# A change to a kernel

A Trainium2 kernel in raw Bass. Each change is traced through the code before it is run; then its result is given, and at the end why.

## The inputs

From the reference program:

~~~python
D_MODEL = 1024
BATCH = 1
SEQ = 512
DEPTH = 1
DEC_BATCH = 8
DEC_SEQ = 4
PAST_LEN = 2048
PAGE_SIZE = 128
HEAD_DIM = 64
N_MLSTM_HEADS = 8
N_NSA_HEADS = 8
N_KV_HEADS = 2
GQ = N_NSA_HEADS // N_KV_HEADS
MLSTM_W = N_MLSTM_HEADS * HEAD_DIM
NSA_W = N_NSA_HEADS * HEAD_DIM
MIX_WIDTH = MLSTM_W + NSA_W
KV_W = N_KV_HEADS * HEAD_DIM
MLSTM_CHUNK = 64
MLSTM_CONV = 4
CMP_BLOCK = 32
SEL_BLOCK = 64
SEL_TOPK = 16
WINDOW = 512
NSA_QBLOCK = 64
N_BUCKETS = 32
MAX_DISTANCE = 128
D_FF = 2688
FFN_CONV = 3
ALPHA = (2.0 * DEPTH) ** 0.25
BETA = (8.0 * DEPTH) ** -0.25
LN_EPS = 1e-5
IN_SIZES = (2 * MLSTM_W, MLSTM_W, MLSTM_W, N_MLSTM_HEADS, N_MLSTM_HEADS,
            NSA_W, KV_W, KV_W, KV_W, KV_W, KV_W, KV_W, 3 * N_NSA_HEADS)
IN_WIDTH = sum(IN_SIZES)
kernel_name = "hymba_mlstm_nsa_convffn_decode_step"
~~~

The reference program's inputs, by name, type and shape:

~~~text
x_prompt: float32 [1, 512, 1024]
x_sample: float32 [8, 4, 1024]
cache_nsa_kv: float32 [160, 128, 4, 2, 64]
cache_win_kv: float32 [8, 512, 2, 2, 64]
state_mlstm_c: float32 [8, 8, 64, 64]
state_mlstm_n: float32 [8, 8, 64]
state_mlstm_m: float32 [8, 8]
state_mlstm_conv: float32 [8, 3, 1024]
state_ffn_conv: float32 [8, 2, 5376]
page_table: int32 [8, 16]
w_in: float32 [1024, 3368]
b_in: float32 [3368]
mlstm_conv_w: float32 [4, 1024]
mlstm_conv_b: float32 [1024]
mlstm_norm_w: float32 [512]
nsa_pool_w: float32 [2, 32, 2]
rel_bias: float32 [32, 8]
w_out: float32 [1024, 1024]
ln1_w: float32 [1024]
ln1_b: float32 [1024]
w_up: float32 [1024, 5376]
b_up: float32 [5376]
ffn_conv_w: float32 [3, 5376]
ffn_conv_b: float32 [5376]
w_down: float32 [2688, 1024]
b_down: float32 [1024]
ln2_w: float32 [1024]
ln2_b: float32 [1024]
~~~

## The kernel

This version passes the check below. Parts that the changes do not touch are left out, as marked.

~~~python
import math
from contextlib import ExitStack
import numpy as np
import concourse.bass as bass
from concourse import mybir
F32 = mybir.dt.float32
F32R = mybir.dt.float32r
I32 = mybir.dt.int32
ALU = mybir.AluOpType
ACT = mybir.ActivationFunctionType
AX = mybir.AxisListType.X
D = 1024
KD = D // 128
T = 512
QT = T // 128
NB, TS = 8, 4
# ... lines 17 to 19 left out
NT = T + NS
HALF = T // 2
H, HD = 8, 64
NG, GQ = 2, 4
ZT = 27
UP = 42
FT = UP // 2
DOWN_PARTS = 3
KP = FT // DOWN_PARTS
RING = 4
# ... lines 30 to 36 left out
PAIRS, LAG = QT * 2 * GQ, 2
# ... lines 38 to 48 left out
Z_SK, Z_WK, Z_SV, Z_WV, Z_CK, Z_CV = 5, 6, 7, 8, 9, 10
Z_MQ, Z_MK, Z_MO, Z_MV = 11, 15, 19, 23
G_I, G_F, G_N = 0, 32, 64
def table(*widths):
    at, n = {}, 0
    for name, w in widths:
        at[name] = (n, w)
# ... lines 56 to 157 left out
    for n, at in enumerate(places):
# ... lines 159 to 163 left out
def layer(nc, a):
    with ExitStack() as ctx:
        def sb(name, shape, dt=F32):
            return ctx.enter_context(nc.sbuf_tensor(name, shape, dt))
        def sem(name):
            return ctx.enter_context(nc.semaphore(name))
# ... lines 170 to 177 left out
        with ExitStack() as scope:
            xt_r, zt_r, wring_r, whi, mixt_r, arena_r = (
                scope.enter_context(nc.sbuf_tensor(*t)) for t in large("_r", F32R))
        xt, zt, wring, whi_f, mixt, arena = (sb(*t) for t in large("", F32))
        raw_lo, work = xt_r, xt[:, :, :].rearrange("p k c -> p (k c)")
# ... lines 183 to 208 left out
        q4 = [ctx.enter_context(nc.psum_tensor(f"q{i}", [128, 2, 512], F32)) for i in range(4)]
        bank = [q4[i // 2][:, i % 2, :] for i in range(8)]
# ... lines 211 to 216 left out
        def vec(name, i, p0=0, p1=128):
            n = COL[name][0] + i
            return col[p0:p1, n:n + 1]
# ... lines 220 to 233 left out
        ctv = smem[:, 0:2048].rearrange("p (c n) -> p c n", c=4)
# ... lines 235 to 278 left out
        scaled = [spare[:, 600 * n:600 * n + NT] for n in range(2)]
# ... lines 280 to 306 left out
        st = sm[:, 40:56]
        gr = sm[:, 56:64]
        def wide(t, n=KD):
# ... lines 310 to 316 stand in the diff
        def f_hi_of(i):
            if i < KD:
                return mixt_r[:, i, :]
# ... lines 320 to 322 left out
        w_hi, w_lo = sem("w_hi"), sem("w_lo")
        x_hi, x_lo, m_hi, m_lo = sem("x_hi"), sem("x_lo"), sem("m_hi"), sem("m_lo")
        f_hi, f_lo = sem("f_hi"), sem("f_lo")
        w_land = [sem(f"w_land{i}") for i in range(RING)]
        w_used = sem("w_used")
# ... lines 328 to 336 left out
        gl_set, ml_rc, ml_r, ml_d, ml_s, ml_x, ml_w, ml_a = (sem(n) for n in (
            "gl_set", "ml_rc", "ml_r", "ml_d", "ml_s", "ml_x", "ml_w", "ml_a"))
        ml_st, ml_ce, ml_v, ml_cb, ml_n, ml_wv = (sem(n) for n in ("ml_st", "ml_ce", "ml_v", "ml_cb", "ml_n", "ml_wv"))
        ml_sd, ml_hn, ml_t, ml_mx = (sem(n) for n in ("ml_sd", "ml_hn", "ml_t", "ml_mx"))
        sd_in, sd_pe, sd_dve, sd_x, sd_e, sd_at = (sem(n) for n in ("sd_in", "sd_pe", "sd_dve", "sd_x", "sd_e", "sd_at"))
        sd_int, sd_iv, sd_hn, sd_vx, sd_u, sd_cn = (sem(n) for n in ("sd_int", "sd_iv", "sd_hn", "sd_vx", "sd_u", "sd_cn"))
        sd_end, sd_qz, sd_qm, sd_sc, sd_cm = (sem(n) for n in ("sd_end", "sd_qz", "sd_qm", "sd_sc", "sd_cm"))
        np_kv, np_kvs, np_cs, np_cx, np_ce, np_ct = (sem(n) for n in ("np_kv", "np_kvs", "np_cs", "np_cx", "np_ce", "np_ct"))
        np_cv = sem("np_cv")
        np_s, np_x, np_e, np_t, np_te, np_o = (sem(n) for n in ("np_s", "np_x", "np_e", "np_t", "np_te", "np_o"))
        np_p, np_cp = sem("np_p"), sem("np_cp")
        np_pv = sem("np_pv")
        tb_rest = sem("tb_rest")
        st_cp, st_n, st_cs = sem("st_cp"), sem("st_n"), sem("st_cs")
        np_mx = sem("np_mx")
# ... lines 352 to 354 left out
        rw_hi, rw_lo, rw_u = sem("rw_hi"), sem("rw_lo"), sem("rw_u")
# ... lines 356 to 382 left out
        def step(eng, which, ins):
            s = {"dve": dve_step, "act": act_step, "pool": pool_step, "pe": pe_step}[which]
            count[which] += 1
            ins.then_inc(s, 1)
            eng.wait_ge(s, count[which])
        def landed(eng, i):
            eng.wait_ge(w_land[i % RING], 16 * (i // RING + 1))
        def by_sequence(buf, n, width):
            at = buf.shape[2] - NB * width
            return buf[:, n % buf.shape[1], at:at + NB * width].rearrange("p (b t) -> p b t", b=NB)
        def bc(ap, n):
            return ap.unsqueeze(len(ap.shape)).broadcast_to(list(ap.shape) + [n])
        ITEMS = [(a["w_in"], n, 1024) for n in range(ZT)] + [(a["w_out"], n, 1024) for n in range(KD)] \
            + [(a["w_up"], n, 1024) for n in range(UP)] \
            + [(a["w_down"], n, KP * 128) for n in range(KD * DOWN_PARTS)]
        I_OUT, I_UP, I_DOWN = ZT, ZT + KD, ZT + KD + UP
        def high(eng, out, src):
            return eng.activation(out, src, ACT.Copy)
        def low(eng, out, src, hi):
# ... lines 402 to 408 stand in the diff
        def split_lo(dve, i):
            dve.wait_ge(w_hi, i + 1)
# ... lines 411 to 416 stand in the diff
            return [a["pool"][bass.DynSlice(page, 1), :, :].rearrange("a p c -> (a p) c") for page in ids]
        def ring_item(g, i, k):
# ... lines 419 to 462 left out
        def stream_values(eng, kind, g, c):
            rows = page_rows(kind, PAGES * SG * g + c, PAGES, SG)
            home, land, _, behind = values_home(g, c)
# ... lines 466 to 489 left out
        def _(sp):
            def load_weights(i):
                if i >= RING:
                    sp.wait_ge(w_used, i - RING + 1)
                w, n, width = ITEMS[i]
                sp.dma_start(wring[:, i % RING, 0:width], w[n]).then_inc(w_land[i % RING], 16)
# ... lines 496 to 515 left out
            for n in range(ZT):
# ... lines 517 to 520 left out
                if n == Z_CV + 2:
                    sp.wait_ge(z_dve, Z_CV)
# ... lines 523 to 533 left out
            sp.dma_start(ctv, a["ct"]).then_inc(sd_in, 16)
            sp.dma_start(ntv, a["nt"]).then_inc(sd_in, 16)
            sp.wait_ge(w_used, ZT)
            for i in range(I_OUT, I_OUT + RING):
                load_weights(i)
            sp.wait_ge(np_mx, QT)
            sp.dma_start(n0, a["n0"]).then_inc(sd_in, 16)
            sp.wait_ge(ml_ce, QT)
            sp.dma_start(a["out_c_p"], carried[:, QT % 2]).then_inc(st_cp, 16)
            sp.wait_ge(ml_mx, 4)
# ... lines 544 to 549 left out
            sp.wait_ge(sd_end, 2)
# ... lines 551 to 553 left out
            sp.dma_start(a["out_c_s"], ctv).then_inc(st_cs, 16)
# ... lines 555 to 573 left out
        def _(pool):
# ... lines 575 to 594 left out
            for s in range(4):
                for q in range(2):
                    pool.tensor_copy(by_block(rows[64 * q:64 * q + 8, s]),
                                     bc(by_head(ident[0:8, 0:8])[:, q], 128)).then_inc(ml_rc, 1)
# ... lines 599 to 610 left out
            pool.wait_ge(w_used, ZT)
# ... lines 612 to 615 left out
            pool.wait_ge(tok_k_ev, 2 * (QT + 1))
# ... lines 617 to 621 left out
            pool.wait_ge(np_pv, PAIRS)
# ... lines 623 to 626 left out
            for t in range(4):
                c3 = ctv[:, t, :].rearrange("p (b e) -> p b e", b=NB)
                pool.tensor_tensor(c3, c3, bc(scb[:, 8 * t:8 * t + 8], HD), ALU.mult).then_inc(sd_cm, 1)
            pool.wait_ge(sd_end, 2)
# ... lines 631 to 638 left out
        def _(act):
            def link(ins):
                step(act, "act", ins)
            act.dma_start(col[:, :], a["cols"]).then_inc(consts, 16)
            def x_high(k):
                act.wait_ge(xin[k // 2], 16)
                high(act, arena_hi[:, k, :], xt[:, k, :]).then_inc(x_hi, 1)
# ... lines 646 to 657 left out
            def conv_rows(m):
# ... lines 659 to 668 left out
                act.activation(us[:, :, 3:7], q4[n % 2][:, 1, HALF:HALF + NS].rearrange("p (b t) -> p b t", b=NB),
                               ACT.Identity, bias=vec("b_in", n)).then_inc(z_act, 1)
            def sigmoid_rows(n):
# ... lines 672 to 677 left out
                act.activation(dst[:, T:NT], src[:, 1, HALF:HALF + NS], ACT.Sigmoid, bias=b).then_inc(z_act, 1)
# ... lines 679 to 764 left out
            for n in range(ZT):
# ... lines 766 to 768 left out
                else:
                    act.wait_ge(w_used, n + 1)
# ... lines 771 to 814 left out
            def probs(m):
                w, slot = 128 * (m // 8) + 128, m % 3
                act.wait_ge(np_x, m + 1)
# ... lines 818 to 821 left out
            def probs_t(m):
                w = 128 * (m // 8) + 128
                if m >= 2:
                    act.wait_ge(np_pv, m - 1)
                for g in range(NG):
                    act.wait_ge(np_t, NG * m + g + 1)
                    act.activation(ptb[:, m % 2, g, 0:w], bank[4 + g][:, 0:w], ACT.Copy).then_inc(np_te, 1)
            for m in range(PAIRS + LAG):
                i, c = m // 8, m % 8
                if m == 0:
                    for n in range(QT + 1):
# ... lines 833 to 836 left out
                if 2 < m < 4 * QT + 2 and m % 4 == 3:
# ... lines 838 to 841 left out
                if m < PAIRS:
                    probs(m)
                if m < PAIRS and c == 5:
# ... lines 845 to 857 stand in the diff
            act.activation(s32[:, 64:96], s32[:, 32:64], ACT.Exp).then_inc(sd_e, 1)
            act.wait_ge(sd_pe, 5)
# ... lines 860 to 868 stand in the diff
                shift = norm_rows[n][0]
                act.activation(shift[:, 0:T].rearrange("p (c t) -> p c t", c=2), q4[2][:, :, 0:HALF], ACT.Copy, scale=float(KD))
                act.activation(shift[:, T:NT], q4[2][:, 1, HALF:HALF + NS], ACT.Copy, scale=float(KD)).then_inc(ln_act, 1)
# ... lines 872 to 876 left out
            def raw_high(m):
                act.activation(raw_hi[:, m, 0:NT], xt[:, m, :], ACT.Identity, scale=vec("ln1_w", m)).then_inc(rw_hi, 1)
# ... lines 879 to 881 left out
            for m in range(KD):
                if m == 1:
                    shifted(0)
                    squared(0, 0)
# ... lines 886 to 893 stand in the diff
            act.wait_ge(st_n, 16)
            act.wait_ge(prep, 5)
# ... lines 896 to 899 left out
            def gated_hi(i):
                act.wait_ge(f_done, i + 1)
                high(act, f_hi_of(i), zt[:, i, :]).then_inc(f_hi, 1)
            for n in range(UP):
# ... lines 904 to 925 left out
                act.activation(tf[:, n % 4, 0:560], u[:, 0:560], ACT.Identity, bias=vec("fconv_b", n),
                               scale=vec("fconv_w", n)).then_inc(f_one, 1)
# ... lines 928 to 947 left out
            act.activation(mean[:, T:NT], q4[2][:, 1, HALF:HALF + NS], ACT.Copy).then_inc(ln_act, 1)
# ... lines 949 to 958 left out
            for m in range(KD):
                act.wait_ge(ln_u, m + 1)
                act.activation(xt[:, m, :], xt[:, m, :], ACT.Identity, bias=vec("ln2_b", m),
                               scale=vec("ln2_w", m)).then_inc(ln_y, 1)
        @block.vector
        def _(dve):
            def link(ins):
                step(dve, "dve", ins)
            def x_low(k):
                dve.wait_ge(x_hi, k + 1)
                low(dve, xt_lo[:, k, :], xt[:, k, :], arena_hi[:, k, :]).then_inc(x_lo, 1)
# ... lines 970 to 990 left out
            def rows_out(n):
                dve.wait_ge(w_used, n + 1)
# ... lines 993 to 997 left out
            def gates_in():
                dve.wait_ge(w_used, Z_G + 1)
# ... lines 1000 to 1032 left out
            def table_rows():
                dve.wait_ge(nd_pe, 1)
                dve.tensor_tensor(ohp[0:8, NREL:2 * NREL].rearrange("p (c n) -> p c n", c=2),
                                  ohp[0:8, NREL:2 * NREL].rearrange("p (c n) -> p c n", c=2),
                                  q4[3][0:8, :, 0:NREL // 2], ALU.add).then_inc(rel_sb, 1)
# ... lines 1038 to 1080 left out
            def past_scores(g, u):
# ... lines 1082 to 1086 left out
                ins = dve.tensor_scalar(score[:, g, 512 * u:512 * u + n], t[:, 0:n], biasw[:, 100:101], None,
                                        ALU.add)
                if n < 512:
                    ins = dve.tensor_tensor(score[:, g, 1920:2048], t[:, n:512], biasw[:, 384:512], ALU.add)
                ins.then_inc(nd_se, 1)
# ... lines 1092 to 1198 left out
            def cmp_scores(i):
# ... lines 1200 to 1211 left out
                dve.tensor_tensor(v, v, bc(cmx, n), ALU.subtract).then_inc(np_cx, 1)
            def cmp_probs(i):
# ... lines 1214 to 1219 left out
                dve.tensor_tensor(v, v, bc(gsc, 4 * i + 4), ALU.mult).then_inc(np_cp, 1)
            def logits(m):
# ... lines 1222 to 1224 left out
                if m >= 3:
                    dve.wait_ge(np_t, NG * (m - 2))
                for g in range(NG):
                    ins = dve.tensor_tensor_reduce(out=pb[:, slot, g, 0:w], in0=bank[g][:, 0:w],
# ... lines 1229 to 1231 left out
                dve.tensor_scalar(mxs[:, 4 + slot, :], mxs[:, slot, :], -1.0, None, ALU.mult).then_inc(np_x, 1)
            def gated(m):
                i, k, j, slot = m // 8, m // 4 % 2, m % 4, m % 3
                dve.wait_ge(np_e, NG * m + 2)
# ... lines 1236 to 1240 left out
            def mixed(i):
                dve.wait_ge(np_pv, 8 * i + 8)
                dve.tensor_copy(mixt[:, 4:8, 128 * i:128 * i + 128],
                                bank[6].rearrange("p (j t) -> p j t", j=4)).then_inc(np_mx, 1)
# ... lines 1245 to 1263 left out
            def products(c):
                dve.wait_ge(ml_s, c + 1)
# ... lines 1266 to 1268 left out
            def divided(c):
# ... lines 1270 to 1281 left out
                ins = dve.tensor_tensor(hv, num[:, :, :, 0:HD], bc(r, HD), ALU.mult)
                if c == 0:
                    ins.then_inc(ml_cb, 1)
# ... lines 1285 to 1297 left out
            for q in range(2):
                p = slice(64 * q, 64 * q + 64)
                ins = dve.tensor_copy(rescale[p].rearrange("p (c t) -> p c t", t=4),
# ... lines 1301 to 1306 left out
            for m in range(PAIRS + 2):
# ... lines 1308 to 1317 left out
                if m == 2:
                    dve.wait_ge(np_kv, 1)
                    dve.tensor_tensor(vblk, bank[7][:, 0:HD].unsqueeze(1).broadcast_to([128, H, HD]),
                                      bc(k128("hblk"), HD), ALU.mult).then_inc(np_kvs, 1)
                if m < PAIRS and c == 4:
                    cmp_scores(i)
                if m < PAIRS and c == 6:
                    cmp_probs(i)
                if 2 <= m < 4 * QT + 2:
                    mlstm[(m - 2) % 4]((m - 2) // 4)
                if 6 <= m < 4 * QT + 6 and m % 4 == 2:
# ... lines 1329 to 1343 stand in the diff
            dve.tensor_copy(qm[:, :, :, 0:TS], zt[:, Z_MQ:Z_MQ + 4, T:NT].rearrange("p t (b q) -> p t b q", b=NB)) \
                .then_inc(sd_qm, 1)
            F_, G_, M_, MT, X1, X3, X4, XN, WI, WKE, SCE, EM, DN, QN, T1, VS = (s(c) for c in range(16))
# ... lines 1347 to 1351 left out
            dve.tensor_tensor(g3, bc(G_, 32), ident[0:32, 0:32].unsqueeze(1).broadcast_to([32, 8, 32]),
# ... lines 1353 to 1359 left out
            dve.tensor_tensor(w3, w3, bc(M_, 32), ALU.subtract).then_inc(sd_x, 1)
# ... lines 1361 to 1374 left out
            dve.tensor_tensor(wks.rearrange("p (h d) -> p h d", h=H), tk[0:32, QT, :].rearrange("p (h d) -> p h d", h=H),
                              bc(WKE, HD), ALU.mult).then_inc(sd_dve, 1)
            dve.wait_ge(sd_dve, 4)
            def expand(h):
                if h >= 4:
                    dve.wait_ge(sd_u, h - 3)
                dve.tensor_tensor(vexp[:, h % 4, :].rearrange("p (b e) -> p b e", b=NB),
                                  wvs[:, HD * h:HD * h + HD].unsqueeze(1).broadcast_to([32, NB, HD]),
                                  bc(k32("bm"), HD), ALU.mult).then_inc(sd_vx, 1)
            dve.tensor_reduce(DN, aa.rearrange("p (h s) -> p h s", h=H), AX, ALU.add)
            q8 = tmp[:, 0, :].rearrange("p (h b) -> p h b", h=H)
            link(dve.tensor_tensor(q8, bank[5][0:32, 256:320].rearrange("p (h b) -> p h b", h=H),
                                   k32("bm").unsqueeze(1).broadcast_to([32, 8, 8]), ALU.mult))
# ... lines 1388 to 1406 stand in the diff
            link(dve.tensor_tensor(hcs, inter, bank[6][0:32, :].rearrange("p (h d) -> p h d", h=H), ALU.add))
            dve.wait_ge(sd_dve, 5)
# ... lines 1409 to 1412 left out
            link(dve.tensor_tensor(hcs, hcs, bc(T1, HD), ALU.mult))
            link(dve.tensor_reduce(T1, hcs, AX, ALU.add))
            link(dve.scalar_tensor_tensor(out=hcs, in0=bc(T1, HD), scalar=-1.0 / HD, in1=hcs,
# ... lines 1416 to 1419 left out
            for c in range(2):
                p = slice(64 * c, 64 * c + 64)
# ... lines 1422 to 1426 left out
            dve.tensor_tensor(hcs, hcs, bc(VS, HD), ALU.mult).then_inc(sd_hn, 1)
            dve.wait_ge(sd_pe, 9)
            for t in range(4):
                last = dve.scalar_tensor_tensor(out=mixt[:, t, T:NT], in0=bank[4][:, 32 * t:32 * t + 32],
# ... lines 1431 to 1438 stand in the diff
            n3 = n0.rearrange("p (h d) -> p h d", h=H)
            link(dve.tensor_tensor(n3, n3, bc(sc8[:, :], HD), ALU.mult))
            dve.wait_ge(sd_pe, 8)
            dve.tensor_tensor(n3, n3, bank[5][0:8, :].rearrange("p (h d) -> p h d", h=H), ALU.add).then_inc(sd_end, 1)
            def state_added(t):
                dve.wait_ge(sd_cm, t + 1)
                dve.wait_ge(sd_u, 2 * t + 2)
                dve.tensor_tensor(ctv[:, t, :], ctv[:, t, :], bank[6 + t % 2], ALU.add).then_inc(sd_cn, 1)
            def residual(base, m):
# ... lines 1448 to 1454 left out
                else:
                    link(dve.tensor_tensor(t, raw_lo[:, m, 0:NT].bitcast(F32), raw_hi[:, m, 0:NT].bitcast(F32), ALU.add))
                    link(dve.tensor_tensor(t, t, rstd, ALU.mult))
                    link(dve.scalar_tensor_tensor(out=t, in0=mean, scalar=vec("ln1_w", m), in1=t, op0=ALU.mult,
                                                  op1=ALU.subtract))
                    link(dve.tensor_scalar(t, t, -ALPHA, var[:, m:m + 1], ALU.mult, ALU.add))
                    if m >= 1:
                        link(dve.tensor_tensor(t, t, norm_rows[1][0], ALU.subtract))
# ... lines 1463 to 1469 stand in the diff
                                             op0=ALU.mult, op1=ALU.add).then_inc(ln_d, 1)
                else:
                    dve.tensor_tensor(t2, t2, p[:, :, 0:HALF], ALU.add)
                    dve.tensor_tensor(t[:, T:NT], t[:, T:NT], p[:, 1, HALF:HALF + NS], ALU.add).then_inc(ln_d, 1)
# ... lines 1474 to 1487 left out
            def raw_low(m):
                dve.wait_ge(rw_hi, m + 1 if m == 0 else m + 2)
                dve.scalar_tensor_tensor(out=raw_lo[:, m, 0:NT], in0=xt[:, m, :], scalar=vec("ln1_w", m),
                                         in1=raw_hi[:, m, 0:NT].bitcast(F32), op0=ALU.mult,
                                         op1=ALU.subtract).then_inc(rw_lo, 1)
# ... lines 1493 to 1497 left out
            def inverse(n):
# ... lines 1499 to 1503 left out
                dg = scaled[0]
                dve.tensor_tensor(by_block(dg[:, 0:T]), ident.unsqueeze(1).broadcast_to([128, 4, 128]),
                                  bc(tok5[:, 0:4], 128), ALU.mult)
                dve.tensor_tensor(dg[:, T:NT], ident[:, 128 - NS:128], tok5[:, 4:5].broadcast_to([128, NS]),
                                  ALU.mult).then_inc(ln_dve, 1)
            for m in range(KD):
                if m == 1:
# ... lines 1511 to 1513 left out
                    for c, name in ((NT, "ln1_w"), (NT + 1, "ln1_b")):
                        low(dve, raw_lo[:, :, c], col[:, COL[name][0]:COL[name][0] + KD], raw_hi[:, :, c])
# ... lines 1516 to 1522 stand in the diff
                    state_added(0)
                    state_added(1)
# ... lines 1525 to 1530 left out
            def gated_lo(i):
                dve.wait_ge(f_hi, i + 1)
                low(dve, zt_lo[:, i, :], zt[:, i, :], f_hi_of(i)).then_inc(f_lo, 1)
            def gate(i):
                dve.wait_ge(f_gelu, i + 1)
                dve.wait_ge(f_conv, 2 * i + 2)
                t1, t2 = tf[:, 2 * i % 4, :], tf[:, (2 * i + 1) % 4, :]
                s1, s2 = (by_sequence(tf, n, 6)[:, :, 0:TS] for n in (2 * i, 2 * i + 1))
                dve.tensor_tensor(zt[:, i, 0:T], t1[:, 0:T], t2[:, 0:T], ALU.mult)
# ... lines 1540 to 1546 stand in the diff
                if n >= 2:
                    dve.wait_ge(f_u, n - 1)
                c1 = p[:, 1, HALF + NS:HALF + NS + 1]
                dve.tensor_scalar(rowsum[:, n % 2:n % 2 + 1], p[:, 1, HALF + NS + 1:HALF + NS + 2], vec("b_up", n), None,
                                  ALU.add)
                dve.scalar_tensor_tensor(out=t[:, 0:T].rearrange("p (c t) -> p c t", c=2),
                                         in0=mean[:, 0:T].rearrange("p (c t) -> p c t", c=2), scalar=c1,
                                         in1=p[:, :, 0:HALF], op0=ALU.mult, op1=ALU.subtract)
                link(dve.scalar_tensor_tensor(out=t[:, T:NT], in0=mean[:, T:NT], scalar=c1,
                                              in1=p[:, 1, HALF:HALF + NS], op0=ALU.mult, op1=ALU.subtract))
# ... lines 1557 to 1616 left out
        def _(pe):
            def project(out, first, parts, hi, lo, kt, split=None, between=(), width=NT):
                for c in range(parts):
                    i = first + c
                    pe.wait_ge(w_lo, i + 1)
                    for k in range(kt):
                        kk = c * kt + k
                        if split is not None:
                            pe.wait_ge(split, kk + 1)
                        wh = whi[:, i % 2, 128 * k:128 * k + 128]
                        wl = wring_r[:, i % RING, 128 * k:128 * k + 128]
                        end = kk == parts * kt - 1
                        for n, (w, x) in enumerate(((wh, hi(kk)), (wh, lo(kk)), (wl, hi(kk)))):
                            pe.matmul(out[:, 0, 0:HALF], w, x[:, 0:HALF], start=(kk == 0 and n == 0),
                                      stop=(end and n == 2))
                            mm = pe.matmul(out[:, 1, 0:width - HALF], w, x[:, HALF:width],
                                           start=(kk == 0 and n == 0), stop=(end and n == 2))
                        if k == kt - 1:
                            mm.then_inc(w_used, 1)
                        for at, what, args in between:
                            if at == kk:
                                what(*args)
            def by_k(t):
                return lambda k: t[:, k, :]
# ... lines 1641 to 1741 left out
            def importance_t(p):
# ... lines 1743 to 1745 left out
                pe.wait_ge(nc_p, NG * (p + 1))
# ... lines 1747 to 1761 left out
            def outputs_selected(p, c):
                copied("selected", p, c // 4)
                home, land, count, _ = values_home(p, c)
# ... lines 1765 to 1817 left out
            def evicted(n):
# ... lines 1819 to 1823 left out
                elif n < Z_MV:
                    pe.wait_ge(z_act, n - Z_MQ + 2)
                else:
                    pe.wait_ge(z_dve, n - Z_MV + Z_MQ)
# ... lines 1828 to 1872 left out
            def token_columns(i):
                n = 128 if i < QT else NS
                for banks, tiles, free, at in (((2, 4), range(Z_MV, Z_MV + 4), tok_v_ev, i - 1),
# ... lines 1876 to 1878 left out
                    if i >= 2:
                        pe.wait_ge(free, at)
# ... lines 1881 to 1883 left out
            def cmp_keys_and_values():
                pe.wait_ge(tok_v_ev, QT + 1)
                pe.wait_ge(tok_k_ev, 2 * QT + 2)
# ... lines 1887 to 1909 left out
            def output(i, h, v, probs, start=False, stop=False):
                p, j = slice(64 * (h // 4), 64 * (h // 4) + 64), h % 4
                return pe.matmul(bank[6][p, 128 * j:128 * j + 128], v, probs, start=start, stop=stop,
                                 skip_group_check=True)
# ... lines 1914 to 1919 left out
            def scores_n(m):
                i, k, j = m // 8, m // 4 % 2, m % 4
                if m >= 1:
                    pe.wait_ge(np_x, m)
# ... lines 1924 to 1928 left out
            def transposed(m):
                for g in range(NG):
                    pe.wait_ge(np_p, NG * m + g + 1)
                    if m >= 1:
                        pe.wait_ge(np_te, NG * (m - 1) + g + 1)
# ... lines 1934 to 1937 left out
            def values_n(m):
                i, k, j = m // 8, m // 4 % 2, m % 4
                pe.wait_ge(np_te, NG * m + 2)
                if m == 0:
                    pe.wait_ge(np_kvs, 2)
                elif m % 8 == 0:
                    pe.wait_ge(np_mx, i)
# ... lines 1945 to 1949 left out
                mm.then_inc(np_pv, 1)
            def token_rows(c):
                return slice(128 * c, 128 * c + 128)
            def exponents(c):
# ... lines 1954 to 1956 left out
                else:
                    pe.wait_ge(tok_v_ev, QT + 1)
                    pe.wait_ge(tok_k_ev, 2 * QT + 2)
# ... lines 1960 to 1963 left out
            def states(c):
                pe.wait_ge(ml_x, c + 1)
                pe.wait_ge(ml_wv, c + 1)
                for t in range(4):
                    for q in range(2):
                        h, at = 2 * t + q, 260 + 65 * (t % 2)
# ... lines 1970 to 1979 left out
            def scores(c):
                pe.wait_ge(ml_ce, c + 1)
                for t in range(4):
                    for q in range(2):
                        p = slice(64 * q, 64 * q + 64)
                        mm = pe.matmul(bank[2 + q][:, 128 * t:128 * t + 128], zt[p, Z_MK + t, token_rows(c)],
                                       zt[p, Z_MQ + t, token_rows(c)], start=True, stop=True)
                mm.then_inc(ml_s, 1)
            def values(c):
                pe.wait_ge(ml_a, c + 1)
                for t in range(4):
                    for q in range(2):
# ... lines 1992 to 2000 stand in the diff
                    for n in range(QT + 1):
                        token_columns(n)
                if m == 1:
                    cmp_keys_and_values()
                if 2 <= m < 4 * QT + 2:
# ... lines 2006 to 2010 left out
                if LAG <= m < PAIRS + LAG:
                    transposed(m - LAG)
                if m < PAIRS and c == 3:
                    cmp_scores(i)
                if m < PAIRS and c == 7:
# ... lines 2016 to 2034 stand in the diff
                    step(pe, "pe", mm)
                q = zt[half(h), Z_MQ + h // 2, T:NT]
                pe.matmul(b5[0:32, 32 * h:32 * h + 32], q, zt[half(h), Z_MK + h // 2, T:NT], start=True, stop=True)
                mm = pe.matmul(b5[0:32, 256 + 8 * h:264 + 8 * h], q, ntv[half(h), h // 2, :], start=True, stop=True)
# ... lines 2039 to 2044 left out
            mm.then_inc(sd_pe, 1)
            pe.wait_ge(sd_qm, 1)
# ... lines 2047 to 2055 stand in the diff
            pe.wait_ge(sd_at, 1)
            for h in range(H):
                mm = pe.matmul(b6[0:32, HD * h:HD * h + HD], at_sb[:, 32 * h:32 * h + 32],
# ... lines 2059 to 2065 left out
            def state_update(h):
                t = h // 2
                pe.wait_ge(sd_vx, h + 1)
                if t >= 2:
                    pe.wait_ge(sd_cn, t - 1)
                pe.matmul(bank[6 + t % 2][half(h), :], tk[0:32, QT, HD * h:HD * h + HD], vexp[:, h % 4, :],
                          start=True, stop=True).then_inc(sd_u, 1)
            def decode_rows():
                pe.wait_ge(sd_hn, 2)
                for t in range(4):
                    mm = pe.transpose(b4[:, 32 * t:32 * t + 32], hcs[:, 2 * t:2 * t + 2, :].rearrange("p h d -> p (h d)"),
                                      ident[0:32, 0:32])
                mm.then_inc(sd_pe, 1)
# ... lines 2079 to 2081 left out
            def token_means(src, out, first=True, last=True):
                for j, t in enumerate((0, 128, 256, 384, NT - 128)):
                    mm = pe.matmul(out[:, j:j + 1], src[:, t:t + 128], avg[:, 0:1], start=(first and j == 0), stop=last,
                                   skip_group_check=True)
                return mm
            def first_mean(n):
                pe.wait_ge(ln_d, unshifted(n))
                average(xt[:, 0, :], q4[2]).then_inc(ln_pe, 1)
            def means():
                pe.wait_ge(ln_a, KD - 1)
                token_means(norm_rows[0][1], bank[6])
                average(norm_rows[0][1], q4[2]).then_inc(ln_pe, 1)
                token_means(norm_rows[0][2], bank[7]).then_inc(ln_pe, 1)
            def spread(n):
                if n == 0:
                    pe.wait_ge(ln_dve, 2)
                else:
# ... lines 2099 to 2116 stand in the diff
                elif m >= 3:
# ... lines 2118 to 2134 stand in the diff
            pe.wait_ge(ln_a, 2 * KD - 3)
            total, squares = norm_rows[1][1:3]
            average(total, q4[2], last=False).then_inc(ln_pe, 1)
            pe.wait_ge(ln_d, shifted_rows(1, KD - 1))
            average(xt[:, KD - 1, :], q4[2], first=False).then_inc(ln_pe, 1)
# ... lines 2140 to 2164 left out
def pieces(w, kt):
    k, n, _ = w.shape
# ... lines 2167 to 2250 left out
~~~

## The check

Each version is built for the chip and then run in the instruction-level simulator with its race detector on. The run must end, and the outputs must be finite and agree with the reference within bounds. A version can fail by a data race, a semaphore race, a deadlock, NaN or inf, wrong values, a read of memory that it has not written, or a refusal by the build. The simulator fills memory that was never written with NaN and refuses most reads of bytes that still belong to an earlier tile.

## Change 1, to the kernel above

~~~diff
--- before.py
+++ after.py
@@ -310,7 +310,10 @@
             return t[:, 0:n * NT].rearrange("p (k c) -> p k c", k=n)
         xt_lo, mixt_lo, zt_lo = xt_r, mixt_r, zt_r
         arena_hi = wide(arena_r)
-        mix_hi = [arena_r[:, n:n + 4 * NT].rearrange("p (k c) -> p k c", k=4) for n in (0, 4640)]
+        mix_hi = [arena_r[:, 0:4 * NT].rearrange("p (k c) -> p k c", k=4), zt_r[:, Z_SV:Z_CV + 1, :]]
+        out_whi = [(zt_r[:, Z_MK, 0:512], zt_r[:, Z_MK + 1, 0:512]), (zt_r[:, Z_MQ + 3, 0:512], zt_r[:, Z_MK + 3, 0:512])]
+        MIX_PIECES = [(1, slice(0, 4), slice(0, HALF)), (1, slice(0, 4), slice(HALF, T - 128)), (1, slice(0, 4), slice(T - 128, NT))] \
+            + [(0, slice(t, t + 1), slice(0, T)) for t in range(4)] + [(0, slice(0, 4), slice(T, NT))]
         raw_hi = arena_r[:, 6816:6816 + KD * (NT + 2)].rearrange("p (k c) -> p k c", k=KD)
         f_hi_arena = wide(arena_r, 12)
         f_hi_last = zt_r[:, 21:27, :].rearrange("p k c -> p (k c)")[:, 2256:2256 + NT]
@@ -402,7 +405,9 @@
             return eng.tensor_tensor(out, src, hi.bitcast(F32), ALU.subtract)
         def split_hi(act, i):
             landed(act, i)
-            if i >= 2:
+            if i in (I_OUT + 2, I_OUT + 3):
+                act.wait_ge(np_pv, PAIRS)
+            elif i >= 2:
                 act.wait_ge(w_used, i - 1)
             w = ITEMS[i][2]
             high(act, whi[:, i % 2, 0:w], wring[:, i % RING, 0:w]).then_inc(w_hi, 1)
@@ -411,6 +416,29 @@
             w = ITEMS[i][2]
             low(dve, wring_r[:, i % RING, 0:w], wring[:, i % RING, 0:w],
                 whi[:, i % 2, 0:w]).then_inc(w_lo, 1)
+        def out_split_hi(act, m):
+            i = I_OUT + m
+            landed(act, i)
+            for s in range(2):
+                ins = high(act, out_whi[m][s], wring[:, i % RING, 512 * s:512 * s + 512])
+            ins.then_inc(w_hi, 1)
+        def out_split_lo(dve, m):
+            i = I_OUT + m
+            dve.wait_ge(w_hi, i + 1)
+            for s in range(2):
+                ins = low(dve, wring_r[:, i % RING, 512 * s:512 * s + 512], wring[:, i % RING, 512 * s:512 * s + 512], out_whi[m][s])
+            ins.then_inc(w_lo, 1)
+        def mix_piece(n):
+            h, k, c = MIX_PIECES[n]
+            k2 = slice(4 * h + k.start, 4 * h + k.stop)
+            return mix_hi[h][:, k, c], mixt[:, k2, c], mixt_lo[:, k2, c]
+        def mixed_high(act, n):
+            hi, f, _ = mix_piece(n)
+            high(act, hi, f).then_inc(m_hi, 1)
+        def mixed_low(dve, n):
+            hi, f, lo = mix_piece(n)
+            dve.wait_ge(m_hi, n + 1)
+            low(dve, lo, f, hi).then_inc(m_lo, 1)
         def page_rows(eng, first, step, n):
             _, ids = nc.values_load_multi_w_load_instructions(ptab[0:1, first:first + step * (n - 1) + 1:step], engines=(eng,),
                                                               min_val=0, max_val=POOL_PAGES - 1)
@@ -845,13 +873,22 @@
                     cmp_exp(i)
                 if m >= 8 and c == 0:
                     cmp_probs_t(i - 1)
+                if m == 20:
+                    act.wait_ge(ml_s, QT)
+                    act.wait_ge(np_mx, 2)
+                    mixed_high(act, 0)
+                if m in (22, 24):
+                    out_split_hi(act, (m - 22) // 2)
+                if m == 28:
+                    act.wait_ge(np_mx, 3)
+                    mixed_high(act, 1)
             act.wait_ge(ml_n, QT)
             act.activation(var[:, :], var[:, :], ACT.Sqrt, bias=epsc[:, :], scale=1.0 / HD).then_inc(ml_sd, 1)
             act.wait_ge(np_mx, QT)
-            for k in range(4):
-                high(act, mix_hi[1][:, k, :], mixt[:, 4 + k, :]).then_inc(m_hi, 1)
-            for i in range(2):
-                split_hi(act, I_OUT + i)
+            mixed_high(act, 2)
+            for t in range(4):
+                act.wait_ge(ml_mx, t + 1)
+                mixed_high(act, 3 + t)
             act.wait_ge(sd_x, 1)
             act.activation(gmk, gmk, ACT.Exp)
             act.wait_ge(sd_x, 2)
@@ -860,9 +897,9 @@
             act.activation(at_sb, bank[4][0:32, 0:256], ACT.Copy).then_inc(sd_at, 1)
             act.wait_ge(sd_hn, 1)
             act.activation(s32[:, 120:128], s32[:, 120:128], ACT.Sqrt, bias=epsc[0:32, :], scale=1.0 / HD).then_inc(sd_at, 1)
+            split_hi(act, I_OUT + 2)
             act.wait_ge(sd_end, 1)
-            for k in range(4):
-                high(act, mix_hi[0][:, k, :], mixt[:, k, :]).then_inc(m_hi, 1)
+            mixed_high(act, 7)
             def shifted(n):
                 act.wait_ge(ln_pe, pe_stat(n, "first"))
                 act.wait_ge(stored, 16 * 4)
@@ -886,8 +923,8 @@
                     raw_high(0)
                     high(act, raw_hi[:, :, NT], col[:, COL["ln1_w"][0]:COL["ln1_w"][0] + KD])
                     high(act, raw_hi[:, :, NT + 1], col[:, COL["ln1_b"][0]:COL["ln1_b"][0] + KD]).then_inc(rw_hi, 1)
-                split_hi(act, I_OUT + m + 2)
                 if m >= 1:
+                    split_hi(act, I_OUT + m + 2)
                     squared(0, m)
                     raw_high(m)
             act.wait_ge(consts, NCONST + 16)
@@ -1329,15 +1366,22 @@
                     centred_heads((m - 6) // 4)
                 if 6 <= m < 4 * QT + 6 and m % 4 == 3:
                     head_variance((m - 7) // 4)
+                if m == 21:
+                    mixed_low(dve, 0)
+                if m in (23, 25):
+                    out_split_lo(dve, (m - 23) // 2)
+                if m == 29:
+                    mixed_low(dve, 1)
             mixed(QT - 1)
             dve.wait_ge(ml_sd, 1)
             link(dve.reciprocal(var[:, :], var[:, :]))
             dve.tensor_tensor(hc[:, :, :, :].rearrange("p j h d -> p (j h) d"),
                               hc[:, :, :, :].rearrange("p j h d -> p (j h) d"), bc(var[:, :], HD),
                               ALU.mult).then_inc(ml_hn, 1)
+            mixed_low(dve, 2)
             for t in range(4):
                 dve.wait_ge(ml_t, t + 1)
-                dve.scalar_tensor_tensor(out=mixt[:, t, 0:T], in0=bank[t % 2], scalar=vec("norm_w", t),
+                dve.scalar_tensor_tensor(out=mixt[:, t, 0:T], in0=bank[4 + t % 2], scalar=vec("norm_w", t),
                                          in1=zt[:, Z_MO + t, 0:T], op0=ALU.mult, op1=ALU.mult).then_inc(ml_mx, 1)
             s = lambda c: s32[:, 8 * c:8 * c + 8]
             dve.wait_ge(sd_qz, 1)
@@ -1388,19 +1432,13 @@
             link(dve.tensor_reduce(QN, q8, AX, ALU.add))
             link(dve.tensor_tensor(QN, QN, WI, ALU.mult))
             dve.tensor_tensor(DN, DN, QN, ALU.add).then_inc(sd_dve, 1)
-            def mixed_low(n):
-                dve.wait_ge(m_hi, n + 1)
-                h, k = (1, n) if n < 4 else (0, n - 4)
-                low(dve, mixt_lo[:, 4 * h + k, :], mixt[:, 4 * h + k, :], mix_hi[h][:, k, :]).then_inc(m_lo, 1)
-            for n in range(4):
-                mixed_low(n)
-            for i in range(2):
-                split_lo(dve, I_OUT + i)
+            for n in range(3, 7):
+                mixed_low(dve, n)
             for c in range(2):
                 dve.wait_ge(sd_int, c + 1)
                 out = inter.rearrange("p (t c) d -> p c t d", c=2)[:, c]
                 wi = WI.rearrange("p (t c) -> p c t", c=2)[:, c]
-                dve.tensor_tensor(out, bank[2 + c][0:32, 0:256].rearrange("p (t d) -> p t d", t=4), bc(wi, HD),
+                dve.tensor_tensor(out, bank[1 - c][0:32, 256 * c:256 * c + 256].rearrange("p (t d) -> p t d", t=4), bc(wi, HD),
                                   ALU.mult).then_inc(sd_iv, 1)
             dve.wait_ge(sd_iv, 2)
             dve.wait_ge(sd_pe, 6)
@@ -1431,8 +1469,8 @@
                                                 scalar=vec("norm_w", t), in1=zt[:, Z_MO + t, T:NT],
                                                 op0=ALU.mult, op1=ALU.mult)
             last.then_inc(sd_end, 1)
-            for n in range(4, KD):
-                mixed_low(n)
+            mixed_low(dve, 7)
+            split_lo(dve, I_OUT + 2)
             for h in range(4):
                 expand(h)
             dve.wait_ge(sd_in, 48)
@@ -1463,7 +1501,7 @@
             def added(base, m):
                 dve.wait_ge(w_used, I_OUT + m + 1 if base == 0 else I_DOWN + DOWN_PARTS * (m + 1))
                 t = xt[:, m, :]
-                t2, p = t[:, 0:T].rearrange("p (c t) -> p c t", c=2), q4[m % 2]
+                t2, p = t[:, 0:T].rearrange("p (c t) -> p c t", c=2), q4[(m + 1) % 2]
                 if base == 0 and m == 0:
                     dve.scalar_tensor_tensor(out=t2, in0=t2, scalar=ALPHA, in1=p[:, :, 0:HALF], op0=ALU.mult, op1=ALU.add)
                     dve.scalar_tensor_tensor(out=t[:, T:NT], in0=t[:, T:NT], scalar=ALPHA, in1=p[:, 1, HALF:HALF + NS],
@@ -1516,7 +1554,8 @@
                     raw_low(0)
                 residual(0, m)
                 added(0, m)
-                split_lo(dve, I_OUT + m + 2)
+                if m >= 1:
+                    split_lo(dve, I_OUT + m + 2)
                 if m == 0:
                     for h in range(4, H):
                         expand(h)
@@ -1540,7 +1579,7 @@
                 dve.tensor_tensor(zt[:, i, T:NT].rearrange("p (b t) -> p b t", b=NB), s1, s2,
                                   ALU.mult).then_inc(f_done, 1)
             def scaled_rows(n):
-                p, t = q4[n % 2], scaled[n % 2]
+                p, t = q4[(n + 1) % 2], scaled[n % 2]
                 dve.wait_ge(w_used, I_UP + n + 1)
                 if n == 0:
                     dve.wait_ge(ln_act, act_stat(0, "copied"))
@@ -1992,9 +2031,30 @@
                         mm = pe.matmul(bank[2 + q][:, 65 * t:65 * t + 65], wx[:, 512 * q + 128 * t:512 * q + 128 * t + 128],
                                        tv[:, c, 2 * t + q, :], start=True, stop=True)
                 mm.then_inc(ml_v, 1)
+            def out_products(m, ks, c):
+                cols = (slice(0, HALF), slice(HALF, NT))[c]
+                out = q4[(m + 1) % 2][:, c, 0:cols.stop - cols.start]
+                for k in ks:
+                    wh = out_whi[m][k // 4][:, 128 * (k % 4):128 * (k % 4) + 128]
+                    wl = wring_r[:, (I_OUT + m) % RING, 128 * k:128 * k + 128]
+                    hi, lo = mix_hi[1 - k // 4][:, k % 4, cols], mixt_lo[:, (k + 4) % KD, cols]
+                    for n, (w, x) in enumerate(((wh, hi), (wh, lo), (wl, hi))):
+                        mm = pe.matmul(out, w, x, start=(k == 0 and n == 0), stop=(k == KD - 1 and n == 2),
+                                       skip_group_check=True)
+                return mm
             mlstm = (exponents, states, scores, values)
             for m in range(PAIRS + LAG + 1):
                 i, c = m // 8, m % 8
+                if m == 27:
+                    pe.wait_ge(m_lo, 1)
+                    pe.wait_ge(w_lo, I_OUT + 1)
+                if m in (27, 28):
+                    out_products(0, (2 * m - 54, 2 * m - 53), 0)
+                if m == PAIRS + 1:
+                    pe.wait_ge(np_x, PAIRS)
+                    pe.wait_ge(w_lo, I_OUT + 2)
+                if m > PAIRS:
+                    out_products(1, (2 * (m - PAIRS) - 2, 2 * (m - PAIRS) - 1), 0)
                 if m < PAIRS:
                     scores_n(m)
                 if m == 0:
@@ -2016,19 +2076,23 @@
                     cmp_transposed(i)
             pe.wait_ge(np_mx, QT)
             pe.wait_ge(ml_hn, 1)
+            pe.wait_ge(np_te, NG * PAIRS)
             for t in range(4):
                 if t >= 2:
                     pe.wait_ge(ml_mx, t - 1)
                 for j in range(QT):
-                    mm = pe.transpose(bank[t % 2][:, 128 * j:128 * j + 128],
+                    mm = pe.transpose(bank[4 + t % 2][:, 128 * j:128 * j + 128],
                                       hc[:, j, 2 * t:2 * t + 2, :].rearrange("p h d -> p (h d)"), ident)
                 mm.then_inc(ml_t, 1)
             b7, b5, b4 = bank[7], bank[5], bank[4]
             half = lambda h: slice(64 * (h % 2), 64 * (h % 2) + 64)
             pe.matmul(b7[0:32, 0:8], k32("trib"), gcol[0:32, 80:88], start=True, stop=True).then_inc(sd_pe, 1)
+            pe.wait_ge(m_lo, 3)
+            out_products(0, range(4), 1)
             pe.wait_ge(sd_dve, 1)
             pe.matmul(b7[0:32, 64:320], ones[0:32, 0:32], gd, start=True, stop=True).then_inc(sd_pe, 1)
             pe.wait_ge(ml_n, QT)
+            pe.wait_ge(ml_mx, 4)
             pe.wait_ge(sd_in, 48)
             for h in (0, 2, 4, 6, 1, 3, 5, 7):
                 if h == 1:
@@ -2047,9 +2111,10 @@
             for t in range(4):
                 for b in range(NB):
                     for c in range(2):
-                        mm = pe.matmul(bank[2 + c][0:32, HD * t:HD * t + HD],
+                        at = 256 * c + HD * t
+                        mm = pe.matmul(bank[1 - c][0:32, at:at + HD],
                                        qm[half(c), t].rearrange("p b x -> p (b x)")[:, 32 * b:32 * b + 32],
-                                       ctv[half(c), t, HD * b:HD * b + HD], start=(t == 0 and b == 0),
+                                       ctv[half(c), t, HD * b:HD * b + HD], start=(c == 0 and t == 0 and b == 0),
                                        stop=(b == NB - 1), skip_group_check=True)
                         if t == 3 and b == NB - 1:
                             mm.then_inc(sd_int, 1)
@@ -2099,18 +2164,32 @@
                     pe.wait_ge(ln_act, 7)
                 pe.matmul(bank[6], ones, scaled[0][:, 0:T], start=True, stop=True)
                 pe.matmul(bank[7][:, 0:NS], ones, scaled[0][:, T:NT], start=True, stop=True).then_inc(ln_pe, 1)
+            def first_tiles():
+                pe.wait_ge(m_lo, 7)
+                out_products(0, range(4, KD), 0)
+                pe.wait_ge(sd_iv, 2)
+                out_products(1, range(4, KD), 0)
+                decode_rows()
+                pe.wait_ge(m_lo, KD)
+                out_products(0, range(4, KD), 1).then_inc(w_used, 1)
+                state_update(0)
+                state_update(1)
+                pe.wait_ge(sd_end, 2)
+                out_products(1, range(4), 1)
+                state_update(2)
+                state_update(3)
+                out_products(1, (4, 5), 1)
+                first_mean(0)
+                out_products(1, (6, 7), 1).then_inc(w_used, 1)
+                state_update(4)
+                state_update(5)
             def out_tile(m):
-                if m == 1:
-                    pe.wait_ge(sd_end, 2)
                 if m == 2:
                     pe.wait_ge(ln_d, unshifted(0))
                 if m >= 3:
                     pe.wait_ge(ln_d, shifted_rows(0, m - 2))
-                project(q4[m % 2], I_OUT + m, 1, lambda n: mix_hi[1 - n // 4][:, n % 4, :], lambda n: mixt_lo[:, (n + 4) % KD, :], KD, m_lo if m == 0 else None,
-                        {0: [(3, decode_rows, ()), (7, state_update, (0,)), (7, state_update, (1,))],
-                         1: [(1, state_update, (2,)), (1, state_update, (3,)), (3, first_mean, (0,)),
-                             (6, state_update, (4,)), (6, state_update, (5,))],
-                         2: [(3, state_update, (6,)), (3, state_update, (7,))]}.get(m, ()))
+                project(q4[(m + 1) % 2], I_OUT + m, 1, lambda n: mix_hi[1 - n // 4][:, n % 4, :], lambda n: mixt_lo[:, (n + 4) % KD, :],
+                        KD, None, [(3, state_update, (6,)), (3, state_update, (7,))] if m == 2 else ())
             def down_tile(m):
                 if m == 2:
                     pe.wait_ge(ln_d, unshifted(1))
@@ -2118,17 +2197,17 @@
                     pe.wait_ge(ln_d, shifted_rows(1, m - 2))
                 else:
                     pe.wait_ge(f_u, UP - 1 + m)
-                project(q4[m % 2], I_DOWN + DOWN_PARTS * m, DOWN_PARTS, f_hi_of, by_k(zt_lo), KP,
+                project(q4[(m + 1) % 2], I_DOWN + DOWN_PARTS * m, DOWN_PARTS, f_hi_of, by_k(zt_lo), KP,
                         f_lo if m == 0 else None, [(3, first_mean, (1,))] if m == 1 else ())
-            pe.wait_ge(ml_mx, 4)
-            for m in range(KD):
+            first_tiles()
+            for m in range(2, KD):
                 out_tile(m)
             for n in range(UP):
                 if n < 2:
                     pe.wait_ge(ln_d, shifted_rows(0, KD - 2 + n))
                 else:
                     pe.wait_ge(f_u, n - 1)
-                project(q4[n % 2], I_UP + n, 1, by_k(raw_hi), by_k(raw_lo), KD, rw_lo if n == 0 else None,
+                project(q4[(n + 1) % 2], I_UP + n, 1, by_k(raw_hi), by_k(raw_lo), KD, rw_lo if n == 0 else None,
                         {0: [(4, means, ())], 1: [(2, spread, (0,))]}.get(n, ()), NT + 2)
             for m in range(KD):
                 down_tile(m)
~~~

### Trace

1. The hunks, in order.
 - Names: `mix_hi[1]` moves from arena columns 4640 to `zt_r` tiles 7..10; `out_whi` takes `zt_r` tiles 15, 16, 14, 18, columns 0:512; `MIX_PIECES` has 8 pieces.
 - `split_hi` waits `np_pv` for items I_OUT+2 and +3; helpers `out_split_hi/lo` and `mixed_high/low` are added.
 - ACT: pieces 0 and 1 and two weight splits go inside the pair loop; pieces 2..6 after it; `split_hi(I_OUT+2)` and piece 7 around `sd_end`; the split at m=0 is dropped.
 - DVE: the matching lows; `ml_mx` reads banks 4/5; `inter` reads bank `1 - c`; `added` and `scaled_rows` read `q4[(m+1)%2]`.
 - PE: `out_products` at m=27, 28, 33, 34; transposes go to banks 4/5; the `sd_int` products go to banks 1/0; `first_tiles` replaces tiles 0 and 1; parity flips for out, up and down.

2. Piece counts. ACT issues 0 (m=20), 1 (m=28), 2, 3..6, 7: `m_hi` reaches 8. DVE issues the same order at m=21, m=29, after `ml_hn`, after `DN`, after `sd_end`. Pieces on half 1 cover columns 0:256, 256:384, 384:544; half 0 covers four tiles 0:512, then 512:544. All 8×544 columns are covered once. PE waits 1 for k 0..3 columns 0:256, 3 for the rest of half 1, 7 for half 0 columns 0:256, and 8 for everything. Each wait covers what its products read.

3. Are sources ready? Piece 0 waits `np_mx` 2 (columns 0:256 written by `mixed(0)`, `mixed(1)`), piece 1 waits 3, piece 2 waits 4, pieces 3..6 wait `ml_mx` t+1, and piece 7 waits `sd_end` 1, on the last T:NT write. `mixed(2)` later writes columns 256:384, disjoint from piece 0's in-place low. Closed.

4. Does `out_whi` destroy live data? Tiles 14, 15, 16, 18 columns 0:512 are read by `scores(c)`; scores(3) is at PE m=2+14=16, and ACT at m=20 waits `ml_s` QT before the first write at m=22. Columns T:NT, which `qm` and the sample q·k products read, are not written. For tiles 7..10, the earlier reads are on left-out lines; `np_mx` 2 implies `np_pv` 16, and the Trainium skill (TensorE) says matmuls complete in program order. No printed later reader exists before `gate`, which follows the up products. Closed for the printed lines.

5. Weights. I_OUT=27. The loads of 27..30 are issued after `w_used` 27, before SP's wait on `np_mx` QT, so m=22 can see them. `w_hi` becomes 28, 29; DVE m=23 and 25 wait 28 and 29; `w_lo` becomes 28, 29; PE m=27 waits 28 and m=33 waits 29. Then `split_hi(I_OUT+2)` gives 30, and DVE waits 30. The loops supply +3..+9 from m=1, so none is skipped or doubled. Items 29 and 30 use whi slots 1 and 0 and wait `np_pv` PAIRS, after projection items 25 and 26; item 31 waits `w_used` 30, after item 29's product. Closed.

6. Can the pair loop deadlock? ACT m=20 has already issued `probs(20)` when it waits `np_mx` 2; that needs only pairs 0..15. DVE m=21 waits ACT m=20. ACT m=28 waits for pairs 16..23. The line placing `mixed(i)` in DVE's loop is left out; its call for i=3 just after the loop fits m=8i+10 or slightly later, ahead of m=21 and m=29. Nothing printed makes a cycle.

7. PSUM in the loop. Tile 0's early products use `q4[1][:,0]`, bank 2. mLSTM used banks 2 and 3; its last value step is at m=17, and `m_lo` 1 comes from DVE m=21 behind `divided(3)`. Pair scores use banks 0/1, probability transposes 4/5, outputs 6. Compressed scores at m=27 have their bank lines left out; scores(0) at m=4 fills all 512 columns of 2 and 3 just after the compressed scores of m=3, so those are unlikely to be there. Tile 1 uses bank 0 after `np_x` 32, when all logits have been read. Closed.

8. Moved transposes use banks 4/5 after `np_te` 64, so ACT's last copies are done. Banks 4 and 5 are then reused by the sample products; the added `ml_mx` 4 wait precedes them. PE's `m_lo` 3 wait needs `mixed_low(2)`, which DVE places before its `ml_t` loop and whose high on ACT stands behind `ml_n` QT and `np_mx` QT. No cycle.

9. Does the `sd_int` half in bank 0 break an open group? Tile 1 opens bank 0 columns 0:256 with start at k=0. For c=1, at=256+64t, so columns 256:512, partitions 0:32, with start False. The Trainium skill (PSUM) says a start clears the bits of the whole 2 KiB bank over the written quadrants and other matmuls overwrite where the bit is clear. Tile 1's start covered all four quadrants, and nothing printed writes columns 256:512 since, so b=0 overwrites and b=1..7 add. Tile 1's bits stay set, as c=1 never starts. For c=0, bank 1 starts once at t=0,b=0 and the later t find clear bits. The two row halves alternate on different banks, which also meets that page's row-tile rule.

10. DVE reads bank 0 after `sd_int` 2. In the printed lines PE next writes bank 6 and bank 2; `pe.wait_ge(sd_iv, 2)` stands before tile 1's further bank 0 products. Bank 1 is reopened later still. No collision.

11. `first_tiles`: bank 2 finishes after `m_lo` 7, bank 3 after 8, then `w_used` 28. DVE's `added(0,0)` waits 28 and reads `q4[1]`; `first_mean(0)` waits its `ln_d`; `w_used` 29 follows tile 1. `state_update(2)` stays behind `sd_end` 2. `state_update(4)` needs `sd_vx` 5 and `sd_cn` 1: DVE at m=0 expands 4..7 (waiting `sd_u` 1..4, already issued) and runs `state_added(0)`. Closed.

12. Parity. Out tile 2 uses `q4[1]` after tile 0's `ln_d`; tile m waits on m-2. Up n=0 uses `q4[1]` and waits tile 6, n=1 `q4[0]` waits tile 7; `scaled_rows` matches. Down 0 uses `q4[1]` and waits `f_u` 41, covering n=40. `added` serves both bases. Closed.

13. Arena columns 0:2176 now take pieces 3..6 before the sample decode ends, where the whole half previously waited `sd_end` 1. Which scratch shares those columns is in left-out lines; nothing printed names one. This stays unverified, not a finding.

14. No fault follows from the printed lines. The riskiest new access is the startless product in bank 0 beside tile 1's open sum; tile 1's start over the full bank and the `sd_iv` 2 wait close it. The leftover doubt is a race through the arena columns of step 13. The forecast is a pass.

Verdict before the run: it passes the check (chance of passing: 75 in 100).

### Result

The version passed the check. It also gave the right result on a Trainium2 chip.

## Why change 1 passed

A near version failed with a data race:

~~~text
PsumBankConflict: PSUM bank conflict (core 0): PE WRITE(q0) and the earlier DVE READ(q0) both use PSUM bank 0, partitions 0-31, and nothing orders them: the earlier instruction is DVE instruction #645 and engine PE is only synchronized with DVE instructions through #643.
Prior Instruction I-7211 : DVE TensorTensor wait:S[sd_int]>=2 out=[dt.float32@arena_set+7776:[[11296, 32], [128, 4], [1, 64]]] in=[dt.float32@q0_set+256:[[1024, 32], [1, 256]], dt.float32@zt_set+1761:[[14688, 32], [2, 4], [0, 64]]] op=AluOpType.mult  update:S[sd_iv]++1
[cut]
~~~

From that version to this one:

~~~diff
--- before.py
+++ after.py
@@ -2167,6 +2167,7 @@
             def first_tiles():
                 pe.wait_ge(m_lo, 7)
-                for m in range(2):
-                    out_products(m, range(4, KD), 0)
+                out_products(0, range(4, KD), 0)
+                pe.wait_ge(sd_iv, 2)
+                out_products(1, range(4, KD), 0)
                 decode_rows()
                 pe.wait_ge(m_lo, KD)
~~~

Tile 1 of the output projection now sums in bank 0, columns 0:256, and the sample products for c=1 borrow columns 256:512 of that bank through `bank[1 - c]`. DVE reads them there, in the multiply that ends with `.then_inc(sd_iv, 1)`.

`first_tiles` next writes bank 0 in `out_products(1, range(4, KD), 0)`. The only earlier wait in that function, `pe.wait_ge(m_lo, 7)`, covers the lows up to n=6, which DVE issues before both `sd_iv` multiplies. The `sd_hn` wait in `decode_rows` comes after the product. So `pe.wait_ge(sd_iv, 2)` is what orders the write behind the read.

The near version lacked that wait. Its message names the DVE read: `q0_set+256`, updating `sd_iv`, instruction #645, with PE synchronized only through #643. Number 643 fits the low for n=6, followed by c=0 and c=1. The message does not identify the PE matmul; the restored line makes tile 1's product the likely one.

The message's rule is a shared PSUM bank and partitions, whatever the columns. The Trainium skill's PSUM page says the same: guard by bank × quadrant, not by address. Values hold because tile 1's start at k=0 came earlier and cleared the bank's written bits, so the c=1 products need no start.

The trace in hindsight. Steps 9 and 10 decided it: the shared bank 0 was found, and `pe.wait_ge(sd_iv, 2)` was named as the line that closes it. The piece counts, `w_used` values and out, up and down parities recount as written.

Step 7 guessed where the compressed scores of m=27 lie ("unlikely to be there"), step 6 guessed the place of `mixed(i)`, and step 13 left the arena columns open, all on left-out lines. The passing run found no conflict or race in these places, and the chip run gave the right result, but the lines themselves remain unseen.

To carry over. When a change lets an open matmul sum share a PSUM bank with a short-lived product on other columns, check that the next write to that bank waits for the other engine's last read of it, even though the columns do not overlap.
